# A change to a kernel

A Trainium2 kernel in raw Bass for eight cores. Each change is traced through the code before it is run; then its result is given, and at the end why.

## The inputs

From the reference program:

~~~python
D_MODEL = 2048
BATCH = 2
SEQ = 8192
DEPTH = 1
MIX_WIDTH = D_MODEL
HEAD_DIM = 128
POOL_WINDOWS = (2, 4, 8, 16)
N_POOL_GROUPS = len(POOL_WINDOWS)
POOL_WIDTH = MIX_WIDTH // 4
POOL_GROUP_DIM = POOL_WIDTH // N_POOL_GROUPS
ATTN_WIDTH = MIX_WIDTH - POOL_WIDTH
N_ATTN_HEADS = ATTN_WIDTH // HEAD_DIM
DILATION_PAIRS = ((128, 1), (512, 4), (2048, 16))
N_DIL_GROUPS = len(DILATION_PAIRS)
HEADS_PER_GROUP = N_ATTN_HEADS // N_DIL_GROUPS
BLOCK = 128
D_FF = ((8 * D_MODEL // 3 + 255) // 256) * 256
D_PLE = 256
NUM_BUCKETS = 32
MAX_EXACT = NUM_BUCKETS // 2
MAX_DISTANCE = 2048
EPS = 1e-6
NEG_INF = -1e30
IN_PROJ_WIDTH = POOL_WIDTH + 3 * ATTN_WIDTH
kernel_name = "hymba_pool_dilated_attn_swiglu_ple"
def setup_inputs(seed: int = 0) -> dict:
    key = jax.random.key(seed)
    ks = jax.random.split(key, 16)
    f32 = jnp.float32
    nrm = lambda k, shape, fan_in: jax.random.normal(k, shape, f32) * (fan_in ** -0.5)
    gain = lambda k, shape: 1.0 + 0.05 * jax.random.normal(k, shape, f32)
    return {
        "x": jax.random.normal(ks[0], (BATCH, SEQ, D_MODEL), f32),
        "p": jax.random.normal(ks[1], (DEPTH, BATCH, SEQ, D_PLE), f32),
        "rel_bias": 0.5 * jax.random.normal(ks[2], (NUM_BUCKETS, N_ATTN_HEADS), f32),
        "norm_mix_g": gain(ks[3], (DEPTH, D_MODEL)),
        "w_in": nrm(ks[4], (DEPTH, D_MODEL, IN_PROJ_WIDTH), D_MODEL),
        "pool_w": nrm(ks[5], (DEPTH, N_POOL_GROUPS, POOL_GROUP_DIM, POOL_GROUP_DIM), POOL_GROUP_DIM),
        "pool_scale": gain(ks[6], (DEPTH, POOL_WIDTH)),
        "w_out": nrm(ks[7], (DEPTH, MIX_WIDTH, D_MODEL), MIX_WIDTH),
        "norm_ffn_g": gain(ks[8], (DEPTH, D_MODEL)),
        "w_gate": nrm(ks[9], (DEPTH, D_MODEL, D_FF), D_MODEL),
        "w_up": nrm(ks[10], (DEPTH, D_MODEL, D_FF), D_MODEL),
        "w_down": nrm(ks[11], (DEPTH, D_FF, D_MODEL), D_FF),
        "norm_ple_g": gain(ks[12], (DEPTH, D_MODEL)),
        "w_ple_gate": nrm(ks[13], (DEPTH, D_MODEL, D_MODEL), D_MODEL),
        "w_ple_proj": nrm(ks[14], (DEPTH, D_PLE, D_MODEL), D_PLE),
        "final_norm_g": gain(ks[15], (D_MODEL,)),
    }
~~~

## The kernel

This version passes the check below. Parts that the changes do not touch are left out, as marked.

~~~python
import numpy as np
from contextlib import ExitStack
import concourse.bass as bass
import concourse.mybir as mybir
from concourse.bass_utils import run_bass_kernel_spmd
F32 = mybir.dt.float32
BF16 = mybir.dt.bfloat16
AF = mybir.ActivationFunctionType
ALU = mybir.AluOpType
NT = 2048
D = 2048
KC = 16
DFF = 5632
TT = 1024
EPS = 1e-6
QSCALE = float(128 ** -0.5)
NEG = -1e30
GD = (1, 4, 16)
NB = TT // 128
PARTS = ((0, 12), (12, 12), (24, 12), (36, 8))
G_FFN, G_PLE, G_FIN, G_MIX = range(4)
REGION = (1, 2, 3, 1, 0, 1, 2, 3)
RING3 = (0, 2, 3, 1)
def gate_order():
    units = [(2 * ap + e, b) for ap in range(2) for b in range(NB) for e in range(2)]
    order = []
    for n in range(len(units) + 2):
        if n < len(units):
            order.append(("pg",) + units[n])
        if n >= 2:
            order.append(("pp",) + units[n - 2])
    return order
GATES = gate_order()
class Signal:
    def __init__(self, nc, stack, name, counts):
        self.sem = stack.enter_context(nc.semaphore(name))
        self.value = 0
        self.at = counts.setdefault(name, {})
        self.counted = "end" in self.at
    def tick(self, event, by=1):
        self.value += by
        self.at[event] = self.value
        self.at["end"] = self.value
        return by
    def when(self, event="end"):
        return self.at[event] if self.counted else 1
# ... lines 47 to 55 left out
        for n, key in enumerate(groups):
# ... lines 57 to 61 left out
def head_groups(g, j):
    return [("K", g, j, c) for c in (4, 0, 1, 2, 3)] + [("Q", g, j, c) for c in range(4)]
# ... lines 64 to 76 left out
def spread(steps, slots):
    fill = {}
    for s, k in zip(steps, slots):
        fill.setdefault(k, []).append(s)
    return fill
def in_halves(steps):
    return [("H", s, part) for s in steps for part in range(2)]
def full_order():
    order = stream_order()
    order += [("Q", 2, 0, c) for c in range(4)]
    fill, extra = {}, {}
    for j in range(3):
        fill.update(spread(in_halves([("Q", 2, j + 1, c) for c in range(4)]), [8 * j + n for n in (0, 0, 1, 2, 3, 4, 5, 6)]))
    fill.update(spread(in_halves(head_groups(1, 0)), [24 + n for n in (0, 0, 1, 1, 2, 3, 3, 4, 4, 5, 6, 7, 7, 8, 9, 9, 10, 11)]))
    for j in range(4):
        extra[8 * j + 10] = [("ST", 2, j)]
    order += attention_order(2, fill, extra)
    order += [("V", 1, b) for b in range(20)]
    fill, extra = {}, {}
    for j in range(3):
        fill.update(spread(head_groups(1, j + 1), [8 * j + n for n in (0, 0, 1, 1, 2, 3, 4, 5, 6)]))
    fill.update(spread(head_groups(0, 0), (24, 25, 26, 27, 28, 31, 32, 33, 34)))
    for j in range(4):
        extra[8 * j + 10] = [("ST", 1, j)]
    order += attention_order(1, fill, extra)
    order += [("V", 0, b) for b in range(17)]
    fill, extra = {}, {}
    for j in range(3):
        fill.update(spread(head_groups(0, j + 1), [8 * j + n for n in (0, 0, 1, 1, 2, 3, 4, 5, 6)]))
    for j in range(4):
        extra.setdefault(8 * j + 10, []).append(("ST", 0, j))
        extra.setdefault(8 * j + 12, []).append(("FAC", j))
        for q in range(4):
            extra.setdefault(8 * j + 14 + q, []).append(("FB", j, q))
    pool = {
        24: [("UH",), ("U", 3, 0)], 25: [("U", 3, 1)], 26: [("U", 3, 2)], 27: [("U", 3, 3)],
        28: [("U", 2, 0), ("POST", 3, 0)], 29: [("POST", 3, 1), ("MIX", 3, 0)],
        30: [("U", 2, 1), ("POST", 3, 2), ("MIX", 3, 1)], 31: [("POST", 3, 3), ("MIX", 3, 2)],
        32: [("U", 2, 2), ("MIX", 3, 3)], 33: [("U", 2, 3)],
        34: [("U", 1, 0), ("POST", 2, 0)], 35: [("U", 1, 1), ("POST", 2, 1), ("MIX", 2, 0)],
        36: [("U", 1, 2), ("POST", 2, 2), ("MIX", 2, 1)], 37: [("U", 1, 3), ("POST", 2, 3), ("MIX", 2, 2)],
        38: [("U", 0, 0), ("MIX", 2, 3), ("POST", 1, 0)], 39: [("U", 0, 1), ("POST", 1, 1), ("MIX", 1, 0)],
        40: [("U", 0, 2), ("POST", 1, 2), ("MIX", 1, 1)], 41: [("U", 0, 3), ("POST", 1, 3), ("MIX", 1, 2)],
        42: [("MIX", 1, 3), ("POST", 0, 0), ("POST", 0, 1), ("MIX", 0, 0), ("POST", 0, 2), ("MIX", 0, 1),
             ("POST", 0, 3), ("MIX", 0, 2), ("MIX", 0, 3)],
    }
    for k in range(24, 36):
        fill.setdefault(k, []).extend(pool[k])
    order += attention_order(0, fill, extra)
    for k in range(36, 43):
        order += extra.get(k, [])
        order += pool[k]
    return order
def blocks_of(p):
    return 2 * p, 2 * p + 1
def key_tile(g, blk):
    return 2 * blk if g == 2 else blk // 4 * 5 + blk % 4 if g == 1 else blk
def value_tiles(g, blk):
    if g == 2:
        return blk, 16 + blk
    return key_tile(g, blk), key_tile(g, blk) + 1
def value_place(g, b):
    if g == 2:
        return b, b < 16, b % 16
    if g == 1:
        return (5 * b, True, b) if b < 4 else ((b - 4) // 4 * 5 + 1 + (b - 4) % 4, False, b - 4)
    return b, b == 0, b - 1
def build(counts):
    nc = bass.Bass("TRN2", target_bir_lowering=False)
    def din(name, shape):
        return nc.dram_tensor(name, shape, F32, kind="ExternalInput").ap()
    xh = din("xh", [2 * NT, D])
    pT_d = din("pT_in", [2, 128, NT])
    w_in = din("w_in", [D, 5120])
    w_out = din("w_out", [D, D])
    w_gate = din("w_gate", [D, DFF])
    w_up = din("w_up", [D, DFF])
    w_down = din("w_down", [DFF, D])
    w_pg = din("w_pg", [D, D])
    w_pp = din("w_pp", [256, D])
    poolw_d = din("poolw_in", [128, 4, 128])
    pscale_d = din("pscale_in", [128, 4])
    bias_d = din("bias_in", [3, 4, 128, 2, 256])
    rcnt_d = din("rcnt_in", [128, 4, 16])
    ident_d = din("identf_in", [128, 128])
    sel_d = din("sel_in", [32, 3, 128])
    gbc_d = din("gbc_in", [4, 128, D])
    out_d = nc.dram_tensor("out", [NT, D], F32, kind="ExternalOutput").ap()
    num_d = nc.dram_tensor("num_d", [2, 4, 128, NT], F32, kind="Internal").ap()
    stat_d = nc.dram_tensor("stat_d", [3, 4, 2, 16, 128], F32, kind="Internal").ap()
    f_d = nc.dram_tensor("f_d", [4, 9, NT], BF16, kind="Internal").ap()
    mix_d = nc.dram_tensor("mix_d", [KC, 128, NT], BF16, kind="Internal").ap()
    x_halo = xh[0:NT, :].rearrange("(i r) f -> i r f", r=16)
    x_own = xh[NT:2 * NT, :].rearrange("(i r) f -> i r f", r=16)
    out_own = out_d.rearrange("(i r) f -> i r f", r=16)
    def wview(w, r0, nk, c0, ncols):
        return w[r0:r0 + nk * 128, c0:c0 + ncols].rearrange("(k p) n -> p k n", p=128)
    with ExitStack() as st:
        def sb(stack, name, shape, dt):
            return stack.enter_context(nc.sbuf_tensor(name, shape, dt))
        def signal(name):
            return Signal(nc, st, name, counts)
        identf = sb(st, "identf", [128, 128], F32)
        identb = sb(st, "identb", [128, 128], BF16)
        sel = sb(st, "sel", [32, 3, 128], BF16)
        pscale = sb(st, "pscale", [128, 4], F32)
        minus_half = sb(st, "minus_half", [128, 1], F32)
        bank = [st.enter_context(nc.psum_tensor(f"bank{i}", [128, 512], F32)) for i in range(8)]
        wr = [None] * 4
        wr[0] = sb(st, "wr0", [128, 8192], BF16)
        with ExitStack() as sx:
            nums = [sb(sx, f"nums{i}", [128, 2, 512], F32) for i in range(2)]
            yb = sb(sx, "yb", [128, 3, 512], BF16)
            cal = sb(sx, "cal", [128, 2, 3, 128], F32)
            frow = [sb(sx, f"frow{i}", [32, 512], BF16) for i in range(2)]
        wr[1] = sb(st, "wr1", [128, 8192], BF16)
        with ExitStack() as sx:
            k2 = [sb(sx, f"k2_{j}", [128, 16, 2, 128], BF16) for j in range(2)]
        wr[2] = sb(st, "wr2", [128, 8192], BF16)
        with ExitStack() as sx:
            k2 += [sb(sx, f"k2_{j}", [128, 16, 2, 128], BF16) for j in (2, 3)]
        with ExitStack() as sx:
            u1 = sb(sx, "u1", [128, 16 + NT], F32)
            pooled = sb(sx, "pooled", [128, NT], BF16)
        wr[3] = sb(st, "wr3", [128, 8192], BF16)
        with ExitStack() as sx:
            xnT = sb(sx, "xnT", [128, KC, NT], BF16)
        h = sb(st, "h", [128, NB, D], F32)
        V = [None] * 3
        kb = [None] * 8
        x = [None] * 4
        with ExitStack() as sx:
            V[2] = sb(sx, "V2", [128, 32, 512], BF16)
        with ExitStack() as sx:
            sb(sx, "V2_halo", [128, 16, 512], BF16)
            x[2:4] = [sb(sx, f"x{i}", [128, D], F32) for i in (2, 3)]
        with ExitStack() as sx:
            V[1] = sb(sx, "V1", [128, 20, 512], BF16)
            kb[1] = kb[3] = sb(sx, "kb1", [128, 20 * 128], BF16)
        num0 = [None] * 2
        with ExitStack() as sx:
            V[0] = sb(sx, "V0", [128, 17, 512], BF16)
            kb[5] = kb[7] = sb(sx, "kb0", [128, 17 * 128], BF16)
            num0[0] = sb(sx, "num0", [128, NT], F32)
            split = sb(sx, "split", [128, 9, 128], BF16)
            low = sb(sx, "low", [128, 128], F32)
        hnT = sb(st, "hnT", [128, KC, TT], BF16)
        with ExitStack() as s2:
            with ExitStack() as sx:
                u0 = sb(sx, "u0", [128, 16 + NT], F32)
                pw = [sb(sx, f"pw{i}", [128, 528], F32) for i in range(2)]
                poolw = sb(sx, "poolw", [128, 4, 128], BF16)
                rcnt = sb(sx, "rcnt", [128, 4, 16], F32)
                t16 = sb(sx, "t16", [128, 16], F32)
# ... lines 231 to 246 left out
            P = [sb(s2, f"P{i}", [128, 512], BF16) for i in range(2)]
            PT = [sb(s2, f"PT{i}", [128, 512], BF16) for i in range(2)]
# ... lines 249 to 256 left out
        sg = [sb(st, f"sg{i}", [128, 512], F32) for i in range(3)]
        hb = [sb(st, f"hb{i}", [128, D], BF16) for i in range(2)]
        ss = sb(st, "ss", [128, 3, NB], F32)
        va = sb(st, "va", [128, 3, NB], F32)
        rs = sb(st, "rs", [128, 3, NB], F32)
        actv = act[:, :].rearrange("p (k n) -> p k n", k=12)
        pT = act[:, 8 * TT:10 * TT].rearrange("p (k n) -> p k n", k=2)
        wpp = [act[:, c0:c0 + D].rearrange("p (k n) -> p k n", k=2) for c0 in (10 * TT, 0)]
        const_sp = signal("const_sp")
        const_pool = signal("const_pool")
        const_dve = signal("const_dve")
        w_ld = [signal(f"w_ld{i}") for i in range(4)]
        x_in = [signal(f"x_in{i}") for i in range(4)]
        gmix_in = signal("gmix_in")
        mean_x = signal("mean_x")
        root_x = signal("root_x")
        hx_dve = signal("hx_dve")
        xT_act = signal("xT_act")
        xT_dve = signal("xT_dve")
        tail_pool = signal("tail_pool")
        fill = signal("fill")
        copy_act = signal("copy_act")
        copy_dve = signal("copy_dve")
        bm_in = [signal(f"bm_in{i}") for i in range(2)]
        bias_dve = signal("bias_dve")
        exp_act = signal("exp_act")
        pt_dve = signal("pt_dve")
        num_act = signal("num_act")
        num_out = [signal(f"num_out{i}") for i in range(4)]
        stat_out = signal("stat_out")
        fac_in = signal("fac_in")
        fac_dve = signal("fac_dve")
        fac_act = signal("fac_act")
        f_out = signal("f_out")
        frow_dve = signal("frow_dve")
        frow_in = [signal(f"frow_in{i}") for i in range(2)]
        nums_in = [signal(f"nums_in{i}") for i in range(2)]
        fin_dve = signal("fin_dve")
        y_out = signal("y_out")
        poolw_in = signal("poolw_in")
        rcnt_in = signal("rcnt_in")
        post_dve = signal("post_dve")
        mo_out = [signal(f"mo_out{i}") for i in range(2)]
        mix0_in = signal("mix0_in")
        end2 = [fill, copy_act, copy_dve, *bm_in, bias_dve, exp_act, pt_dve, num_act, *num_out, stat_out, fac_in,
                fac_dve, fac_act, f_out, *frow_in, *nums_in, fin_dve, y_out, poolw_in, rcnt_in, post_dve, *mo_out]
        wpp_in = signal("wpp_in")
        mix_in = [signal(f"mix_in{p}") for p in range(NB // 2)]
        h0_in = [signal(f"h0_in{a}") for a in range(4)]
        h_in = [signal(f"h_in{b}") for b in range(NB)]
        g_in = signal("g_in")
        p_in = signal("p_in")
        fill3 = signal("fill3")
        h_dve = signal("h_dve")
        mean_act = signal("mean_act")
        root_pool = signal("root_pool")
        gated_dve = signal("gated_dve")
        hb_dve = signal("hb_dve")
        hn_act = signal("hn_act")
        gate_act = signal("gate_act")
        prod_dve = signal("prod_dve")
        y_dve = signal("y_dve")
        o_out = [signal(f"o_out{i}") for i in range(2)]
        order = full_order()
        steps = [s[1] if s[0] == "H" else s for s in order if s[0] != "H" or s[2] == 1]
        pair_no = {s[1:]: n for n, s in enumerate(s for s in order if s[0] == "S")}
        head_no = {(g, j): (2 - g) * 4 + j for g in range(3) for j in range(4)}
        pool_no = {c: n for n, c in enumerate((3, 2, 1, 0))}
        last_pv = ("PV", 0, 3, 7)
        slot_of = {("K", 2): 0, ("V", 2): 1, ("Q", 2): 0, ("K", 1): 1, ("Q", 1): 2, ("V", 1): 0, ("K", 0): 3,
                   ("Q", 0): 0, ("V", 0): 1, ("U",): 2}
        def slab_of(s):
            return ("U",) if s[0] in ("U", "UH") else s[:2]
        def copier(s):
            if s[0] in ("Q", "U", "UH", "MIX"):
                return copy_act
            if s[0] == "ST":
                return copy_dve
            return copy_act if s[-1] % 2 == 0 else copy_dve
        last_copy = {}
        for s in steps:
            if s[0] in ("K", "Q", "V"):
                last_copy[(copier(s),) + (s[:2] if s[0] == "V" else s[:3])] = s
        def out_order(tt):
            if tt == 0:
                first = [(a, b) for a in range(2) for b in range(NB)]
            else:
                first = [(a, b) for b in range(NB) for a in range(2)]
            return first + [(a, b) for b in range(NB) for a in (2, 3)]
        slabs, groups3 = [], []
        for tt in range(NT // TT):
            slabs += [("out", tt, a) for a in range(4)]
            groups3 += [("out", tt, a, b) for a, b in out_order(tt)]
            for q, (f0, nf) in enumerate(PARTS):
                for fl in range(f0, f0 + nf):
                    if fl % 4 == 0:
                        slabs += [("g", tt, fl // 4), ("u", tt, fl // 4)]
                    groups3 += [(kind, tt, fl, s) for s in range(2) for kind in ("g", "u")]
                for ap in range(2):
                    slabs += [("dn", tt, q, 2 * ap + e) for e in range(2)]
                    groups3 += [("dn", tt, q, 2 * ap + e, b) for b in range(NB) for e in range(2)]
            slabs += [("pg", tt, a) for a in range(4)]
            groups3 += [(kind, tt, a, b) for kind, a, b in GATES]
        slab_no = {key: n for n, key in enumerate(slabs)}
        slab_last = {}
        for key in groups3:
            if key[0] in ("out", "pg"):
                slab_last[key[:3]] = key
            elif key[0] == "dn":
                slab_last[key[:4]] = key
            elif key[0] in ("g", "u"):
                slab_last[(key[0], key[1], key[2] // 4)] = key
        units = [key for key in groups3 if key[0] in ("g", "pg")]
        unit_no = {key: n for n, key in enumerate(units)}
        def freed3(key):
            if key[0] in ("out", "dn"):
                return h_dve, key
            if key[0] in ("g", "pg"):
                return gate_act, key
            return (prod_dve, key) if key[0] == "u" else (gated_dve, key)
        def unit_end(unit):
            return (prod_dve, ("u",) + unit[1:]) if unit[0] == "g" else (h_dve, unit)
        place, before, reader = {}, {}, {}
        def put(key, n, sig, event):
            place[key] = n
            before[key] = reader.get(n)
            reader[n] = (sig, event)
# ... lines 384 to 408 left out
        for n, key in enumerate(groups3):
            put(key, n % 6, *freed3(key))
        def bank3(key):
            return bank[place[key]]
        def query_place(g, j, c):
            buf = qb[head_no[g, j] % 2][:, :]
            if g == 2:
                return buf.rearrange("p (r i) -> p r i", r=16)[:, :, 32 * c:32 * c + 32]
            if g == 1:
                return buf.rearrange("p (r b a i) -> p r b a i", r=4, b=4, a=4)[:, :, c, :, :]
            return buf.rearrange("p (b r i) -> p b r i", b=16, r=16)[:, 4 * c:4 * c + 4, :, :]
        def query_source(g, src):
            if g == 2:
                return src.rearrange("p (i r) -> p r i", r=16)
            if g == 1:
                return src.rearrange("p (i a r) -> p r a i", a=4, r=4)
            return src.rearrange("p (b i r) -> p b r i", b=4, r=16)
        def keys_of(g, j):
            return k2[j][:, :, :, :].rearrange("p r h i -> p (r h i)") if g == 2 else kb[head_no[g, j] - 4]
        def key_place(g, j, c):
            if g == 2:
                if c < 4:
                    return k2[j][:, 4 * c:4 * c + 4, 0, :]
                return k2[j][:, :, 1, 32 * (c - 4):32 * (c - 4) + 32]
            buf = kb[head_no[g, j] - 4]
            at = 0 if c == 4 else 1 + c
            if g == 1:
                return buf[:, :].rearrange("p (r b i) -> p r b i", r=4, b=5)[:, :, at, :]
            return buf[:, 0:128] if c == 4 else buf[:, 128 + 512 * c:640 + 512 * c]
        def key_source(g, c, src):
            if g == 2:
                return src.rearrange("p (r i) -> p r i", r=4) if c < 4 else src.rearrange("p (i r) -> p r i", r=16)
            if g == 1:
                return src.rearrange("p (i r) -> p r i", r=4)
            return src[:, 0:128] if c == 4 else src
        def sums_place(g, j, t):
            if g == 2:
                return numq[t % 4][:, :]
            if g == 1:
                return numq[t % 4][:, :].rearrange("p (a b i) -> p a b i", a=4, b=4)
            return num0[j % 2][:, :].rearrange("p (r b i) -> p r b i", r=16, i=8)[:, :, 4 * t:4 * t + 4, :]
        def sums_source(g, src):
            if g == 2:
                return src
            if g == 1:
                return src.rearrange("p (b a i) -> p a b i", a=4, b=4)
            return src.rearrange("p (b r i) -> p r b i", b=4, r=16)
        def tensor_program():
# ... lines 457 to 459 left out
            def group(key):
                if before[key]:
                    sig, event = before[key]
                    pe.wait_ge(sig.sem, sig.when(event))
                return bank[place[key]]
            def slab(s):
                key = slab_of(s)
                if key not in seen:
                    pe.wait_ge(w_ld[slot_of[key]].sem, w_ld[slot_of[key]].when(key))
                    seen.add(key)
                return wr[slot_of[key]][:, :].rearrange("p (k n) -> p k n", k=KC)
            def copied(kind, g, j=None):
                key = (kind, g) if j is None else (kind, g, j)
                for sig in (copy_act, copy_dve):
                    if (sig,) + key in last_copy:
                        pe.wait_ge(sig.sem, sig.when(last_copy[(sig,) + key]))
            def turned_x(n):
                pe.wait_ge(xT_act.sem, xT_act.when(n))
                pe.wait_ge(xT_dve.sem, xT_dve.when(n))
# ... lines 479 to 600 left out
            def slab3(key):
                n = slab_no[key]
                landed = w_ld[RING3[n % 4]]
                pe.wait_ge(landed.sem, landed.when(key))
                return wr[RING3[n % 4]]
            def by_token(key, src, b, wv, nk):
                bk = group(key)
                for kk in range(nk):
                    t = pe.matmul(bk[:, :], src[:, kk, :], wv[:, kk, :], start=(kk == 0), stop=(kk == nk - 1))
                t.then_inc(fill3.sem, fill3.tick(key))
            turned = [(pt_dve, "end"), (num_act, "end")]
            def turn(kind, tt, b):
                pe.wait_ge(hb_dve.sem, hb_dve.when((kind, tt, b)))
                for half in range(2):
                    for sig, event in turned[-2:]:
                        pe.wait_ge(sig.sem, sig.when(event))
                    bv = bank[6 + half][:, :].bitcast(BF16)
                    for k in range(8):
                        c = (8 * half + k) * 128
                        t = pe.transpose(bv[:, k * 128:(k + 1) * 128], hb[b % 2][:, c:c + 128], identb[:])
                    t.then_inc(fill3.sem, fill3.tick((kind, tt, b, half)))
                turned.append((hn_act, (kind, tt, b, 1)))
            for tt in range(NT // TT):
# ... lines 624 to 635 left out
                for q, (f0, nf) in enumerate(PARTS):
                    for fl in range(f0, f0 + nf):
                        for s in range(2):
                            if fl == 0:
                                pe.wait_ge(hn_act.sem, hn_act.when(("F", tt, 4 * s + 3, 1)))
                            for kind in ("g", "u"):
# ... lines 642 to 648 left out
                                if fl == 0 and s == 0:
                                    turn("F", tt, 6 if kind == "g" else 7)
                    for ap in range(2):
                        for b in range(NB):
                            for a in (2 * ap, 2 * ap + 1):
                                wv = slab3(("dn", tt, q, a))[:, 0:nf * 512].rearrange("p (a b) -> p a b", a=nf)
                                if a == 0 and b % 4 == 0:
                                    pe.wait_ge(prod_dve.sem, prod_dve.when(("u", tt, f0 + nf - 1, b // 4)))
                                by_token(("dn", tt, q, a, b), actv[:, :, b * 128:(b + 1) * 128], b, wv, nf)
                            if q == 3 and ap == 1 and b >= 2:
                                turn("P", tt, b - 2)
                for kind, a, b in GATES:
# ... lines 661 to 674 left out
        def scalar_program():
            sc = nc.scalar
            def mean_of_x(n):
                c = n // 4
                if c in (3, 5, 6, 7):
                    old = {3: 0, 5: 3, 6: 1, 7: 2}[c]
                    sc.wait_ge(fill.sem, fill.when(("V", 2, 4 * old + 3)))
                    sc.wait_ge(tail_pool.sem, tail_pool.when(4 * old + 3))
                sc.wait_ge(x_in[n % 4].sem, x_in[n % 4].when(n))
                c0 = REGION[c] * 512 + n % 4 * 128
                sc.activation(xnT[:, :, c0:c0 + 128], x[n % 4][:, :].rearrange("p (k n) -> p k n", k=KC), AF.Square,
                              scale=float(D ** -0.5), accum_out=ssx[:, n:n + 1]
                              ).then_inc(mean_x.sem, mean_x.tick(n))
# ... lines 688 to 769 left out
            def mean(kind, n, tt, b, after):
                sc.wait_ge(h_dve.sem, h_dve.when(after))
                if kind != "F" and b < 2:
                    sc.wait_ge(fill3.sem, fill3.when(("F" if kind == "P" else "P", tt, 6 + b, 1)))
                elif kind != "Y" and b >= 2:
                    sc.wait_ge(fill3.sem, fill3.when((kind, tt, b - 2, 1)))
                if mean_act.value:
                    sc.wait_ge(mean_act.sem, mean_act.value)
                sc.activation(hb[b % 2][:], h[:, b, :], AF.Square, scale=float(D ** -0.5),
                              accum_out=ss[:, n, b:b + 1]).then_inc(mean_act.sem, mean_act.tick((kind, tt, b)))
            def copy_turned(kind, tt, b):
                for half in range(2):
                    sc.wait_ge(fill3.sem, fill3.when((kind, tt, b, half)))
                    sc.copy(hnT[:, 8 * half:8 * half + 8, b * 128:(b + 1) * 128],
                            bank[6 + half][:, :].bitcast(BF16).rearrange("p (k n) -> p k n", k=8)
                            ).then_inc(hn_act.sem, hn_act.tick((kind, tt, b, half)))
            def nonlinear(key, func):
                u = unit_no[key]
                if u >= 3:
                    sig, event = unit_end(units[u - 3])
                    sc.wait_ge(sig.sem, sig.when(event))
                sc.wait_ge(fill3.sem, fill3.when(key))
                sc.activation(sg[u % 3][:], bank3(key)[:, :], func).then_inc(gate_act.sem, gate_act.tick(key))
            for s in end2:
                sc.wait_ge(s.sem, s.when())
            for tt in range(NT // TT):
# ... lines 796 to 806 left out
                for b in range(NB):
                    mean("P", 1, tt, b, ("dn", tt, 3, 3, b))
                    if b >= 2:
                        copy_turned("P", tt, b - 2)
                for ap in range(2):
                    for b in range(NB):
                        for e in range(2):
                            nonlinear(("pg", tt, 2 * ap + e, b), AF.Sigmoid)
                            if ap == 0 and b == 0:
                                copy_turned("P", tt, 6 + e)
                        if ap == 1 and b >= 1:
                            mean("Y", 2, tt, b - 1, ("pg", tt, 3, b - 1))
                mean("Y", 2, tt, NB - 1, ("pg", tt, 3, NB - 1))
        def vector_program():
            ve = nc.vector
            ve.memset(minus_half[:], -0.5).then_inc(const_dve.sem, const_dve.tick("all"))
            def normed_x(n):
                if n == 0:
                    ve.wait_ge(gmix_in.sem, gmix_in.when())
                else:
                    ve.wait_ge(fill.sem, fill.when(("T", n - 1, 1)))
                ve.wait_ge(root_x.sem, root_x.when(n))
                ve.scalar_tensor_tensor(out=hx[:], in0=x[n % 4][:], scalar=rsx[:, n:n + 1], in1=gmix[:],
                                        op0=ALU.mult, op1=ALU.mult).then_inc(hx_dve.sem, hx_dve.tick(n))
            normed_x(0)
            for s in steps:
# ... lines 833 to 850 left out
                elif s[0] == "S":
# ... lines 852 to 857 left out
                    some = bm[m % 2][:, :, :]
                    if g == 2 or p % (2 if g == 1 else 8):
                        v = 0 if g == 2 else 1
                        some = bm[m % 2][:, v:v + 1, :].broadcast_to((128, 2, 256))
# ... lines 862 to 881 left out
                elif s[0] == "FAC":
                    j = s[1]
                    def step(name):
                        return fac_dve.tick((j, name))
                    def done(name):
                        ve.wait_ge(fac_dve.sem, fac_dve.when((j, name)))
# ... lines 888 to 891 left out
                    ve.wait_ge(fac_in.sem, fac_in.when((j, "end")))
                    ve.tensor_tensor(out=lo, in0=neg[:, 0, :], in1=neg[:, 1, :], op=ALU.min
                                     ).then_inc(fac_dve.sem, step("min2"))
                    done("min2")
                    ve.tensor_tensor(out=lo, in0=lo, in1=neg[:, 2, :], op=ALU.min
                                     ).then_inc(fac_dve.sem, step("min3"))
                    done("min3")
# ... lines 899 to 951 left out
                    def step(name):
                        return post_dve.tick((c, q, name))
                    def done(name):
                        ve.wait_ge(post_dve.sem, post_dve.when((c, q, name)))
# ... lines 956 to 984 left out
                if s == ("V", 0, 16):
                    ve.wait_ge(fill.sem, fill.when(s))
                    for i in range(2):
                        t = ve.memset(frow[i][:, :], 0.0)
                    t.then_inc(frow_dve.sem, frow_dve.tick("all"))
            def add(key, a, b):
                hv = h[:, b, a * 512:(a + 1) * 512]
                ve.wait_ge(fill3.sem, fill3.when(key))
                ve.tensor_tensor(out=hv, in0=bank3(key)[:, :], in1=hv, op=ALU.add
                                 ).then_inc(h_dve.sem, h_dve.tick(key))
            def normed(kind, n, tt, b):
                if b == 0:
                    ve.wait_ge(g_in.sem, g_in.when((kind, tt)))
                ve.wait_ge(root_pool.sem, root_pool.when((kind, tt, b)))
                ve.scalar_tensor_tensor(out=hb[b % 2][:], in0=h[:, b, :], scalar=rs[:, n, b:b + 1], in1=gbc[:],
                                        op0=ALU.mult, op1=ALU.mult).then_inc(hb_dve.sem, hb_dve.tick((kind, tt, b)))
            def output(tt, b):
                if b == 0:
                    ve.wait_ge(g_in.sem, g_in.when(("Y", tt)))
                ve.wait_ge(root_pool.sem, root_pool.when(("Y", tt, b)))
                ve.scalar_tensor_tensor(out=h[:, b, :], in0=h[:, b, :], scalar=rs[:, 2, b:b + 1], in1=gbc[:],
                                        op0=ALU.mult, op1=ALU.mult).then_inc(y_dve.sem, y_dve.tick((tt, b)))
            for tt in range(NT // TT):
# ... lines 1008 to 1016 left out
                for q, (f0, nf) in enumerate(PARTS):
# ... lines 1018 to 1025 left out
                    ve.wait_ge(h_dve.sem, h_dve.value)
                    for ap in range(2):
                        for b in range(NB):
                            for a in (2 * ap, 2 * ap + 1):
                                add(("dn", tt, q, a, b), a, b)
                            if q == 3 and ap == 1 and b >= 1:
                                normed("P", 1, tt, b - 1)
                normed("P", 1, tt, NB - 1)
                for ap in range(2):
                    for b in range(NB):
                        for a in (2 * ap, 2 * ap + 1):
                            kg, kp = ("pg", tt, a, b), ("pp", tt, a, b)
                            t = sg[unit_no[kg] % 3]
# ... lines 1039 to 1044 left out
                            ve.tensor_tensor(out=hv, in0=t[:], in1=hv, op=ALU.add
                                             ).then_inc(h_dve.sem, h_dve.tick(kg))
                        if ap == 1 and b >= 2:
                            output(tt, b - 2)
                output(tt, NB - 2)
                output(tt, NB - 1)
        def pool_program():
            po = nc.gpsimd
            def load_in(key, *waits):
                for sig, event in waits:
                    po.wait_ge(sig.sem, sig.when(event))
                c0 = 0 if key == ("U",) else 512 * (1 + "QKV".index(key[0]) * 3 + key[1])
                landed = w_ld[slot_of[key]]
                po.dma_start(out=wr[slot_of[key]][:, :].rearrange("p (k n) -> p k n", k=KC),
                             in_=wview(w_in, 0, KC, c0, 512)).then_inc(landed.sem, landed.tick(key, 16))
            po.dma_start(out=identb[:], in_=ident_d).then_inc(const_pool.sem, const_pool.tick("i", 16))
            load_in(("V", 2))
            load_in(("K", 2))
            po.wait_ge(const_dve.sem, const_dve.when())
            def tail(n):
                c0 = REGION[n // 4] * 512 + n % 4 * 128
                po.wait_ge(xT_act.sem, xT_act.when(n))
                po.wait_ge(xT_dve.sem, xT_dve.when(n))
                po.tensor_copy(xnH[:, :, n:512:16], xnT[:, :, c0 + 96:c0 + 128]
                               ).then_inc(tail_pool.sem, tail_pool.tick(n))
            for n in range(32):
                po.wait_ge(mean_x.sem, mean_x.when(n))
                po.tensor_scalar(vax[:, n:n + 1], ssx[:, n:n + 1], EPS, None, ALU.add
                                 ).then_inc(root_x.sem, root_x.tick(("+", n)))
                po.wait_ge(root_x.sem, root_x.when(("+", n)))
                po.tensor_tensor(out=rsx[:, n:n + 1], in0=vax[:, n:n + 1], in1=minus_half[:], op=ALU.pow
                                 ).then_inc(root_x.sem, root_x.tick(n))
                if 3 <= n < 19:
                    tail(n - 3)
            po.wait_ge(const_pool.sem, const_pool.when("i"))
            po.dma_start(out=sel[:], in_=sel_d).then_inc(const_pool.sem, const_pool.tick("s", 16))
            load_in(("Q", 2), (fill, ("K", 2, 3, 7)))
            load_in(("K", 1), (fill, ("V", 2, 31)))
            load_in(("Q", 1), (fill, ("S", 2, 1, 7)))
            load_in(("V", 1), (fill, ("Q", 2, 3, 3)))
            load_in(("K", 0), (fill, ("S", 2, 3, 7)))
            load_in(("Q", 0), (fill, ("V", 1, 19)))
            load_in(("V", 0), (fill, ("K", 1, 3, 3)))
            load_in(("U",), (fill, ("Q", 1, 3, 3)))
            def load_wpp(tt, half):
                po.dma_start(out=wpp[half], in_=wview(w_pp, 0, 2, half * TT, TT)
                             ).then_inc(wpp_in.sem, wpp_in.tick((tt, half), 16))
            def roots(kind, n, tt):
                for b in range(NB):
                    po.wait_ge(mean_act.sem, mean_act.when((kind, tt, b)))
                    po.tensor_scalar(va[:, n, b:b + 1], ss[:, n, b:b + 1], EPS, None, ALU.add
                                     ).then_inc(root_pool.sem, root_pool.tick(("+", kind, tt, b)))
                    po.wait_ge(root_pool.sem, root_pool.when(("+", kind, tt, b)))
                    po.tensor_tensor(out=rs[:, n, b:b + 1], in0=va[:, n, b:b + 1], in1=minus_half[:], op=ALU.pow
                                     ).then_inc(root_pool.sem, root_pool.tick((kind, tt, b)))
            for n, key in enumerate(slabs):
                slot = RING3[n % 4]
                if key == ("g", key[1], 1):
                    roots("F", 0, key[1])
                elif key == ("pg", key[1], 2):
                    roots("P", 1, key[1])
                elif key == ("out", 1, 2):
                    roots("Y", 2, 0)
                if n == 0:
                    po.wait_ge(fill.sem, fill.when(("Q", 0, 3, 3)))
                elif n == 1:
                    po.wait_ge(fill.sem, fill.when(("U", 0, 3)))
                elif n == 2:
                    po.wait_ge(fill.sem, fill.when(("MIX", 0, 3)))
                    po.wait_ge(post_dve.sem, post_dve.when((0, 3)))
                elif n == 3:
                    po.wait_ge(fin_dve.sem, fin_dve.when((3, 3, 2)))
                    po.wait_ge(y_out.sem, y_out.when((3, 3)))
                else:
                    po.wait_ge(fill3.sem, fill3.when(slab_last[slabs[n - 4]]))
                landed, tt = w_ld[slot], key[1]
                if key[0] == "out":
                    src, nk = wview(w_out, 0, KC, key[2] * 512, 512), KC
                elif key[0] == "g":
                    src, nk = wview(w_gate, 0, KC, key[2] * 512, 512), KC
                elif key[0] == "u":
                    src, nk = wview(w_up, 0, KC, key[2] * 512, 512), KC
                elif key[0] == "dn":
                    f0, nk = PARTS[key[2]]
                    src = wview(w_down, f0 * 128, nk, key[3] * 512, 512)
                else:
                    src, nk = wview(w_pg, 0, KC, key[2] * 512, 512), KC
                if key == ("dn", tt, 3, 1):
                    po.wait_ge(fill3.sem, fill3.when(("dn", tt, 2, 3, NB - 1)))
                    po.dma_start(out=pT, in_=pT_d[:, :, tt * TT:(tt + 1) * TT].rearrange("k p n -> p k n")
                                 ).then_inc(p_in.sem, p_in.tick(tt, 16))
                    load_wpp(tt, 0)
                if key == ("pg", tt, 2):
                    po.wait_ge(fill3.sem, fill3.when(("dn", tt, 3, 3, NB - 1)))
                    load_wpp(tt, 1)
                po.dma_start(out=wr[slot][:, 0:nk * 512].rearrange("p (a b) -> p a b", a=nk), in_=src
                             ).then_inc(landed.sem, landed.tick(key, 16))
                if n == 0:
                    po.wait_ge(fill.sem, fill.when(("UH",)))
                    po.dma_start(out=poolw[:], in_=poolw_d).then_inc(poolw_in.sem, poolw_in.tick("all", 16))
                if n < 4:
                    po.wait_ge(fill.sem, fill.when(("U", 0, 3)))
                    po.dma_start(out=h[:, :, n * 512:(n + 1) * 512], in_=x_own[:, 0:NB, n * 512:(n + 1) * 512]
                                 ).then_inc(h0_in[n].sem, h0_in[n].tick("all", 16))
                if n == 3:
                    for s in end2:
                        po.wait_ge(s.sem, s.when())
            roots("Y", 2, NT // TT - 1)
        def sync_program():
            sy = nc.sync
            def load_x(n):
                if n >= 4:
                    sy.wait_ge(hx_dve.sem, hx_dve.when(n - 4))
                src = x_halo[:, n, :] if n < 16 else xh[n * 128:(n + 1) * 128, :]
                sy.dma_start(out=x[n % 4][:], in_=src).then_inc(x_in[n % 4].sem, x_in[n % 4].tick(n, 16))
            load_x(0)
            sy.dma_start(out=gmix[:], in_=gbc_d[G_MIX]).then_inc(gmix_in.sem, gmix_in.tick("all", 16))
            for n in range(1, 4):
                load_x(n)
            sy.dma_start(out=identf[:], in_=ident_d).then_inc(const_sp.sem, const_sp.tick("i", 16))
            sy.dma_start(out=pscale[:], in_=pscale_d).then_inc(const_sp.sem, const_sp.tick("p", 16))
            for n in range(4, 32):
                load_x(n)
            heads = sorted(head_no, key=lambda gj: head_no[gj])
            def load_bm(m):
                g, j = heads[m]
                if m < 2:
                    sy.wait_ge(fill.sem, fill.when(("T", 31, 1)))
                else:
                    sy.wait_ge(bias_dve.sem, bias_dve.when(pair_no[heads[m - 2] + (7,)]))
                sy.dma_start(out=bm[m % 2][:], in_=bias_d[g, j]).then_inc(bm_in[m % 2].sem, bm_in[m % 2].tick(m, 16))
            def load_sums(j, q):
                if (j, q) >= (0, 2):
                    prev = (j, q - 2) if q >= 2 else (j - 1, q + 2)
                    sy.wait_ge(fin_dve.sem, fin_dve.when(prev + (2,)))
                sy.dma_start(out=nums[q % 2][:], in_=num_d[:, j, :, q * 512:(q + 1) * 512].rearrange("g p n -> p g n")
                             ).then_inc(nums_in[q % 2].sem, nums_in[q % 2].tick((j, q), 16))
                sy.dma_start(out=frow[q % 2][0:9, :], in_=f_d[j, :, q * 512:(q + 1) * 512]
                             ).then_inc(frow_in[q % 2].sem, frow_in[q % 2].tick((j, q), 16))
            load_bm(0)
            load_bm(1)
            for s in steps:
                if s[0] == "PV" and s[1] > 0 and s[3] % 2 == 1:
                    _, g, j, p = s
                    t4 = p // 2
                    sy.wait_ge(num_act.sem, num_act.when((g, j, t4)))
                    if g == 2:
                        dst, src = num_d[0, j][:, t4 * 512:(t4 + 1) * 512], numq[t4][:, :]
                    else:
                        dst = num_d[1, j].rearrange("p (a r i) -> p a r i", a=4, r=4)[:, :, t4, :]
                        src = numq[t4][:, :].rearrange("p (a n) -> p a n", a=4)
                    sy.dma_start(out=dst, in_=src).then_inc(num_out[t4].sem, num_out[t4].tick(head_no[g, j], 16))
                elif s[0] == "ST":
                    _, g, j = s
                    m = head_no[g, j]
                    sy.wait_ge(copy_dve.sem, copy_dve.when(s))
                    sy.dma_start(out=stat_d[g, j].rearrange("s b n -> (s b) n"), in_=stT[:, :]
                                 ).then_inc(stat_out.sem, stat_out.tick(m, 16))
                    if m + 2 < 12:
# ... lines 1204 to 1215 left out
                    for e in range(2):
                        tiles = stat_d[1, j, e].rearrange("(r b) (a i) -> a r b i", r=4, a=4)
                        for a in range(4):
                            parts.append((cal[4 * a:4 * a + 4, e, 1, :].rearrange("p (b i) -> p b i", b=4), tiles[a]))
                        parts.append((cal[0:16, e, 0, :].rearrange("p (b i) -> p b i", b=16),
                                      stat_d[0, j, e].rearrange("b (r i) -> r b i", r=16)))
                    for n, (dst, src) in enumerate(parts):
                        sy.dma_start(out=dst, in_=src).then_inc(fac_in.sem, fac_in.tick((j, n), 16))
                    fac_in.at[(j, "end")] = fac_in.value
                    sy.wait_ge(fac_dve.sem, fac_dve.when((j, "end")))
                    sy.dma_start(out=f_d[j].rearrange("k (r i) -> r k i", r=16), in_=split[0:16, :, :]
                                 ).then_inc(f_out.sem, f_out.tick(j, 16))
                    sy.wait_ge(f_out.sem, f_out.when(j))
                    load_sums(j, 0)
                    load_sums(j, 1)
                    if j == 3:
                        sy.wait_ge(fill.sem, fill.when(last_pv))
                        sy.wait_ge(fin_dve.sem, fin_dve.when((2, 3, 2)))
                        sy.wait_ge(y_out.sem, y_out.when((2, 3)))
                        for g in range(3):
                            k = 4 + 4 * g
                            sy.dma_start(out=hnT[:, k:k + 3, :], in_=mix_d[k:k + 3, :, 0:TT].rearrange("k p n -> p k n")
                                         ).then_inc(mix0_in.sem, mix0_in.tick(g, 16))
                elif s[0] == "FB":
                    _, j, q = s
                    if not (j == 3 and q < 2):
                        sy.wait_ge(fin_dve.sem, fin_dve.when((j, q, 2)))
                        sy.dma_start(out=mix_d[4:16].rearrange("(g j) p n -> j p g n", j=4)[j, :, :, q * 512:(q + 1) * 512],
                                     in_=yb[:, :, :]).then_inc(y_out.sem, y_out.tick((j, q), 16))
                    if q < 2:
                        load_sums(j, q + 2)
                elif s == ("UH",):
                    sy.wait_ge(fill.sem, fill.when(s))
                    sy.dma_start(out=rcnt[:], in_=rcnt_d).then_inc(rcnt_in.sem, rcnt_in.tick("all", 16))
                elif s[0] == "MIX" and s[2] == 3:
                    c = s[1]
                    m = pool_no[c] % 2
                    sy.wait_ge(copy_act.sem, copy_act.when(s))
                    r0 = TT if pool_no[c] >= 2 else 0
                    sy.dma_start(out=mix_d[c][:, r0:NT], in_=mo[m][:, r0:NT]
                                 ).then_inc(mo_out[m].sem, mo_out[m].tick(c, 16))
                    if c == 2:
                        for c in (3, 2):
                            sy.wait_ge(mo_out[pool_no[c] % 2].sem, mo_out[pool_no[c] % 2].when(c))
                        sy.dma_start(out=hnT[:, 2:4, :], in_=mix_d[2:4, :, 0:TT].rearrange("k p n -> p k n")
                                     ).then_inc(mix0_in.sem, mix0_in.tick("pool", 16))
            for s in end2:
                sy.wait_ge(s.sem, s.when())
            def load_h(tt, b):
                sy.dma_start(out=h[:, b, :], in_=x_own[:, tt * NB + b, :]).then_inc(h_in[b].sem, h_in[b].tick(tt, 16))
            def load_mix(tt, pair):
                c0 = tt * TT + pair * 256
                sy.wait_ge(fill3.sem, fill3.when(("pg", tt - 1, 3, 2 * pair + 1)))
                sy.dma_start(out=hnT[:, :, pair * 256:(pair + 1) * 256],
                             in_=mix_d[:, :, c0:c0 + 256].rearrange("k p n -> p k n")
                             ).then_inc(mix_in[pair].sem, mix_in[pair].tick(tt, 16))
            def load_gain(n, event):
                sy.dma_start(out=gbc[:], in_=gbc_d[n]).then_inc(g_in.sem, g_in.tick(event, 16))
            for tt in range(NT // TT):
                if tt:
                    sy.wait_ge(y_dve.sem, y_dve.when((tt - 1, NB - 1)))
                load_gain(G_FFN, ("F", tt))
                sy.wait_ge(hb_dve.sem, hb_dve.when(("F", tt, NB - 1)))
                load_gain(G_PLE, ("P", tt))
                sy.wait_ge(hb_dve.sem, hb_dve.when(("P", tt, NB - 1)))
                load_gain(G_FIN, ("Y", tt))
                for b in range(NB):
                    if tt + 1 < NT // TT and b in (0, 1, 3, 5):
                        load_mix(tt + 1, (b + 1) // 2)
                    sy.wait_ge(y_dve.sem, y_dve.when((tt, b)))
                    sy.dma_start(out=out_own[:, tt * NB + b, :], in_=h[:, b, :]
                                 ).then_inc(o_out[b % 2].sem, o_out[b % 2].tick((tt, b), 16))
                    if b >= 1 and tt + 1 < NT // TT:
                        sy.wait_ge(o_out[(b - 1) % 2].sem, o_out[(b - 1) % 2].when((tt, b - 1)))
                        load_h(tt + 1, b - 1)
                if tt + 1 < NT // TT:
                    sy.wait_ge(o_out[(NB - 1) % 2].sem, o_out[(NB - 1) % 2].when((tt, NB - 1)))
                    load_h(tt + 1, NB - 1)
            for s in o_out:
                sy.wait_ge(s.sem, s.when())
        tensor_program()
        scalar_program()
        vector_program()
        pool_program()
        sync_program()
    return nc
def _bucket(n):
    n = np.asarray(n, dtype=np.int32)
    nf = np.maximum(n, 1).astype(np.float32)
    large = 16 + (np.log(nf / np.float32(16)) / np.float32(np.log(2048 / 16)) * np.float32(16)).astype(np.int32)
    large = np.minimum(large, 31)
    return np.where(n < 16, n, large)
def _positions(g):
    p = np.arange(128)
    if g == 2:
        return p
    return 4 * (p % 32) + p // 32 if g == 1 else 16 * (p % 8) + p // 8
def _host_inputs(inp):
    f = lambda a: np.ascontiguousarray(np.asarray(a, dtype=np.float32))
    x = f(inp["x"])
    p = f(inp["p"])[0]
    rel_bias = f(inp["rel_bias"])
    poolw = np.ascontiguousarray(f(inp["pool_w"])[0].transpose(1, 0, 2))
    bias = np.zeros((2, 3, 4, 128, 2, 256), np.float32)
    for g in range(3):
        pos = _positions(g)
        ki = np.arange(256)[None, :]
        off = pos[:, None] + 128 - ki
        valid = (off >= 0) & (off <= 128)
        bk = _bucket(np.maximum(off, 0) * GD[g])
        for j in range(4):
            tb = np.where(valid, rel_bias[bk, 4 * g + j], np.float32(NEG))
            bias[:, g, j] = tb[:, None, :]
            bias[0, g, j, :, 0, 0:128] = NEG
    sel = np.zeros((32, 3, 128), np.float32)
    for k in range(9):
        sel[k, k % 3] = 1.0
    common = {
        "w_in": f(inp["w_in"])[0], "w_out": f(inp["w_out"])[0], "w_gate": f(inp["w_gate"])[0],
        "w_up": f(inp["w_up"])[0], "w_down": f(inp["w_down"])[0], "w_pg": f(inp["w_ple_gate"])[0],
        "w_pp": f(inp["w_ple_proj"])[0], "poolw_in": poolw, "identf_in": np.eye(128, dtype=np.float32), "sel_in": sel,
        "pscale_in": np.ascontiguousarray(f(inp["pool_scale"])[0].reshape(4, 128).T),
        "gbc_in": np.ascontiguousarray(np.broadcast_to(np.stack([
            f(inp["norm_ffn_g"])[0], f(inp["norm_ple_g"])[0], f(inp["final_norm_g"]), f(inp["norm_mix_g"])[0],
        ])[:, None, :], (4, 128, D))),
# ... lines 1341 to 1359 left out
_NC_CACHE = {}
def _get_nc():
    if "nc" not in _NC_CACHE:
        counts = {}
        build(counts)
        _NC_CACHE["nc"] = build(counts)
    return _NC_CACHE["nc"]
def kernel(**inputs):
    maps = _host_inputs(inputs)
    nc = _get_nc()
    res = run_bass_kernel_spmd(nc, maps, core_ids=list(range(8)))
    out = np.zeros((2, 4 * NT, D), np.float32)
    for c in range(8):
        b, qd = c // 4, c % 4
        out[b, qd * NT:(qd + 1) * NT] = np.asarray(res.results[c]["out"], dtype=np.float32)
    return out
~~~

## The check

Each version is built for the chip and then run in the instruction-level simulator with its race detector on. The run must end, and the outputs must be finite and agree with the reference within bounds. A version can fail by a data race, a semaphore race, a deadlock, NaN or inf, wrong values, a read of memory that it has not written, or a refusal by the build. The simulator fills memory that was never written with NaN and refuses most reads of bytes that still belong to an earlier tile.

## Change 1, to the kernel above

~~~diff
--- before.py
+++ after.py
@@ -165,6 +165,7 @@
     num_d = nc.dram_tensor("num_d", [2, 4, 128, NT], F32, kind="Internal").ap()
     stat_d = nc.dram_tensor("stat_d", [3, 4, 2, 16, 128], F32, kind="Internal").ap()
     f_d = nc.dram_tensor("f_d", [4, 9, NT], BF16, kind="Internal").ap()
+    wo_d = nc.dram_tensor("wo_d", [4, 128, 8192], BF16, kind="Internal").ap()
     mix_d = nc.dram_tensor("mix_d", [KC, 128, NT], BF16, kind="Internal").ap()
     x_halo = xh[0:NT, :].rearrange("(i r) f -> i r f", r=16)
     x_own = xh[NT:2 * NT, :].rearrange("(i r) f -> i r f", r=16)
@@ -316,6 +317,7 @@
         gate_act = signal("gate_act")
         prod_dve = signal("prod_dve")
         y_dve = signal("y_dve")
+        wo_out = [signal(f"wo_out{a}") for a in range(4)]
         o_out = [signal(f"o_out{i}") for i in range(2)]
         order = full_order()
         steps = [s[1] if s[0] == "H" else s for s in order if s[0] != "H" or s[2] == 1]
@@ -1118,6 +1120,8 @@
                 else:
                     po.wait_ge(fill3.sem, fill3.when(slab_last[slabs[n - 4]]))
                 landed, tt = w_ld[slot], key[1]
+                if n in (4, 5, 6, 7):
+                    po.wait_ge(wo_out[n - 4].sem, wo_out[n - 4].when())
                 if key[0] == "out":
                     src, nk = wview(w_out, 0, KC, key[2] * 512, 512), KC
                 elif key[0] == "g":
@@ -1137,8 +1141,11 @@
                 if key == ("pg", tt, 2):
                     po.wait_ge(fill3.sem, fill3.when(("dn", tt, 3, 3, NB - 1)))
                     load_wpp(tt, 1)
-                po.dma_start(out=wr[slot][:, 0:nk * 512].rearrange("p (a b) -> p a b", a=nk), in_=src
-                             ).then_inc(landed.sem, landed.tick(key, 16))
+                if key[0] == "out" and tt:
+                    po.dma_start(out=wr[slot][:, :], in_=wo_d[key[2]]).then_inc(landed.sem, landed.tick(key, 16))
+                else:
+                    po.dma_start(out=wr[slot][:, 0:nk * 512].rearrange("p (a b) -> p a b", a=nk), in_=src
+                                 ).then_inc(landed.sem, landed.tick(key, 16))
                 if n == 0:
                     po.wait_ge(fill.sem, fill.when(("UH",)))
                     po.dma_start(out=poolw[:], in_=poolw_d).then_inc(poolw_in.sem, poolw_in.tick("all", 16))
@@ -1275,6 +1282,11 @@
                 if tt:
                     sy.wait_ge(y_dve.sem, y_dve.when((tt - 1, NB - 1)))
                 load_gain(G_FFN, ("F", tt))
+                if tt == 0:
+                    for a in range(4):
+                        landed = w_ld[RING3[a]]
+                        sy.wait_ge(landed.sem, landed.when(("out", 0, a)))
+                        sy.dma_start(out=wo_d[a], in_=wr[RING3[a]][:, :]).then_inc(wo_out[a].sem, wo_out[a].tick("all", 16))
                 sy.wait_ge(hb_dve.sem, hb_dve.when(("F", tt, NB - 1)))
                 load_gain(G_PLE, ("P", tt))
                 sy.wait_ge(hb_dve.sem, hb_dve.when(("P", tt, NB - 1)))
~~~

### Trace

1. The hunks in order.
   - Hunk 1 declares `wo_d`, an Internal DRAM tensor, [4, 128, 8192] BF16.
   - Hunk 2 adds four signals `wo_out[0..3]`.
   - Hunk 3 adds, on the Pool queue at slabs n = 4..7, a wait on `wo_out[n - 4]`.
   - Hunk 4 makes the slab load for `("out", 1, a)` read `wo_d[a]` into all of `wr[slot]`, in place of a casting load from `w_out`. All other slabs keep the old DMA.
   - Hunk 5 makes the sync queue, at tt = 0 after the G_FFN gain load, wait for each `("out", 0, a)` load, store `wr[RING3[a]]` to `wo_d[a]`, and increment `wo_out[a]` by 16.

2. Size and resources. `wo_d` takes 4·128·8192·2 = 8 MiB of DRAM, and no SBUF or PSUM is added. The printed signals come to 80 before the change: 3 const, 4 `w_ld`, 4 `x_in`, 4 `num_out`, 8 `h_in` and so on. With four more the count is 84, against the 256 semaphores on the core, of which some are reserved.

3. Operand legality of the store. `sy.dma_start(out=wo_d[a], in_=wr[RING3[a]][:, :])` has shape [128, 8192] BF16 on both sides. The Trainium skill's DMA page says that a cast needs the GpSimd queue; here no dtype changes, so the sync queue is allowed. Each row is 16 KiB contiguous, and 128 partitions spread over 16 engines, so descriptors per engine are few. The load back, also BF16 to BF16 on Pool, is a plain copy.

4. Slots and slab numbers. Per tt there are 4 out slabs, 11 g plus 11 u (fl = 0, 4, ..., 40), 4·4 = 16 dn, and 4 pg: 46 in all. For tt = 0, out slabs are n = 0..3, with slots RING3 = 0, 2, 3, 1. The store reads `wr[RING3[a]]` for n = a, so slots 0, 2, 3, 1 pair with a = 0, 1, 2, 3. For tt = 1, out slabs are n = 46..49; 46 % 4 = 2, so the slots are 3, 1, 0, 2. A different slot does no harm, because the load writes the slot picked by `slot` and `slab3` computes the same `RING3[n % 4]` from `slab_no[key]`.

5. Layout through the round trip. The first load writes `wr[slot][:, 0:nk * 512]` viewed as "p (a b)", with nk = 16, hence all 8192 elements. The store copies the flat [128, 8192] and the load back restores it flat. Element (p, k·512 + n) is unchanged, so the view `by_token` takes of the slab has the same content. The values are the same BF16 rounding of `w_out`, since the cast happened once on the first load and columns key[2]·512 match index a.

6. Does the store read the slot before the data lands? The wait is `landed.when(("out", 0, a))`, and Pool ticks with `landed.tick(key, 16)` where key = ("out", 0, a), the same tuple on the same `w_ld[RING3[a]]`. The value is cumulative over earlier loads of that slot. Slot 0 had K2, Q2, V1, Q0, so out 0 brings it to 80. Could a later increment satisfy it? The next load on that slot is n = a + 4, which waits for `wo_out[a]`, itself after this wait. Each earlier load on the slot is issued only after PE consumed the previous one, so partial increments do not mix.

7. Could slot reuse overwrite the slot while the store is reading? At n = 4 Pool waits `fill3` for the last matmul of ("out", 0, 0), then `wo_out[0].when()`, then issues the DMA into `wr[0]`. The same pairing holds at n = 5 (slot 2), n = 6 (slot 3) and n = 7 (slot 1). These stores' reads need that completion wait, because the stores are on the sync queue and the reloads on the Pool queue; 16 is the full count. The wait precedes the issue on the same Pool stream, so the write-after-read hazard is closed.

8. Aliases of the slots. `wr[1]` shares addresses with `nums`, `yb`, `cal` and `frow`; `wr[2]` and `wr[3]` share with `k2` halves, and `u1` and `pooled` are laid out there too. Sync stands behind `for s in end2` before the tt loop, so the earlier phase is finished when the stores issue. Nothing new writes the slots: the stores only read.

9. Is the tt = 1 read of `wo_d` ordered after its write? Pool itself waited for each `wo_out[a]` at n = 4..7, long before n = 46..49. Each index a = 0..3 is written once in full, so no byte of `wo_d[a]` is unwritten. The slot target at n = 46 is still protected by `fill3.when(slab_last[slabs[42]])`, that is ("pg", 0, 0).

10. The two-pass counts. `pool_program` is built before `sync_program`, so `wo_out[..].when()` is called before its tick. In the first pass `counted` is false and it gives 1; in the second, `at["end"]` is 16 from the first pass. The first build is discarded. `self.at` keys include "end" through `tick`, so no key is missing.

11. Deadlock? Sync at tt = 0 waits for out 0..3. Pool issues all four at n = 0..3, and only at n = 3 after its DMA waits for `end2`. Those signals come from phase two and do not depend on the new stores; sync has itself passed `end2` by the stores. At n = 4 Pool waits PE on out 0, needing loads already issued, and `wo_out[0]`, needing only sync and the landed load. Sync's next wait is `hb_dve` F, 7, reached after `roots("F", ...)`, which Pool runs at n = 6 after `wo_out[0]` and `wo_out[1]`. The stores for a = 0..3 come before that `hb_dve` wait in sync's stream, so no cycle forms.

12. Neighbours on sync. `load_gain(G_FFN)` is issued ahead of the stores, so `g_in` for F is not held behind them. The later gains and `load_mix` only move after the issue of four stores. Parts of `sync_program` left out lie before `end2` and touch neither `wo_d` nor `wo_out`, names that are new. At n = 4..7 `tt` and `landed` are already set, and the unused `src` for out at tt = 1 is only a view.

13. Weighing. No fault is found. The riskiest new access is the sync store's read of `wr[RING3[a]]` against the Pool load at n = a + 4, closed by `po.wait_ge(wo_out[n - 4].sem, wo_out[n - 4].when())`; the read of `wo_d` at n = 46..49 is closed by the same line. The forecast is that this version passes.

Verdict before the run: it passes the check (chance of passing: 94 in 100).

### Result

The version passed the check. It also gave the right result on a Trainium2 chip.

## Why change 1 passed

A near version failed with a semaphore race:

~~~text
SemaphoreRace: Pool (I-24236) waits for semaphore $178 wo_out >= 16, which can be met by SP (I-24986) (incremented it to 16) and also by SP (I-24992) (incremented it to 64): on hardware the wait may pass after either.
~~~

From that version to this one:

~~~diff
--- before.py
+++ after.py
@@ -318,5 +318,5 @@
         prod_dve = signal("prod_dve")
         y_dve = signal("y_dve")
-        wo_out = signal("wo_out")
+        wo_out = [signal(f"wo_out{a}") for a in range(4)]
         o_out = [signal(f"o_out{i}") for i in range(2)]
         order = full_order()
@@ -1121,6 +1121,6 @@
                     po.wait_ge(fill3.sem, fill3.when(slab_last[slabs[n - 4]]))
                 landed, tt = w_ld[slot], key[1]
-                if n in (4, 5, 6, 7) or key == ("out", 1, 0):
-                    po.wait_ge(wo_out.sem, wo_out.when(min(n - 4, 3)))
+                if n in (4, 5, 6, 7):
+                    po.wait_ge(wo_out[n - 4].sem, wo_out[n - 4].when())
                 if key[0] == "out":
                     src, nk = wview(w_out, 0, KC, key[2] * 512, 512), KC
@@ -1287,5 +1287,5 @@
                         landed = w_ld[RING3[a]]
                         sy.wait_ge(landed.sem, landed.when(("out", 0, a)))
-                        sy.dma_start(out=wo_d[a], in_=wr[RING3[a]][:, :]).then_inc(wo_out.sem, wo_out.tick(a, 16))
+                        sy.dma_start(out=wo_d[a], in_=wr[RING3[a]][:, :]).then_inc(wo_out[a].sem, wo_out[a].tick("all", 16))
                 sy.wait_ge(hb_dve.sem, hb_dve.when(("F", tt, NB - 1)))
                 load_gain(G_PLE, ("P", tt))
~~~

The easiest place to break was the reuse of a weight slot while its store to `wo_d` still reads it. Sync issues four stores in a row with no wait on one another's completion. Pool reloads `wr[0]`, `wr[2]`, `wr[3]` and `wr[1]` at n = 4, 5, 6 and 7. The line that keeps this right is `po.wait_ge(wo_out[n - 4].sem, wo_out[n - 4].when())`. Each semaphore belongs to one store and ends at 16, so 16 can only mean that this store is complete.

The near version ticked a single `wo_out` for all four stores, giving counts of 16, 32, 48 and 64, and Pool waited with `wo_out.when(min(n - 4, 3))`. The message says the wait for 16 can be met by I-24986 or by I-24992, the latter having brought the count to 64. Those are likely the stores a = 0 and a = 3; the message does not give the index.

The rule is in the Trainium skill's DMA page: DMAs need not complete in issue order, the engines of one DMA finish independently, and two in flight on one semaphore can fill each other's count, so each needs its own unless the wait counts all of them. Under the shared count, Pool could overwrite `wr[0]` while store 0 still read it (not run on the chip).

The tt = 1 reads of `wo_d` at n = 46 to 49 follow the same four waits in Pool's program order.

The trace in hindsight. The forecast was right. Step 7 decided it, pairing slot 0, 2, 3, 1 with n = 4, 5, 6, 7 and the full count of 16; it did not spell out that one semaphore per store is what makes 16 unambiguous. Recounted: 80 printed signals before and 84 after, 46 slabs per tt, `w_ld[0]` at 80 for out 0, and `roots("F", 0, key[1])` at n = 6. Step 12 concluded that the left-out sync lines do not use the new names; the pass agrees.

To carry over. When a change adds several DMAs that may be in flight together and each guards the reuse of a different buffer, check that each has its own semaphore or that every wait counts all the DMAs that may be in flight on it, because an intermediate count on a shared one does not say which DMA has finished.
